# Prefetch of the late modulation weights at the start of layer 0: six staging buffers instead of four, loads and matmuls moved between the input-projection pieces, and a new scratch target for the squares of tile 1

A Trainium2 kernel in raw Bass, reviewed for correctness before it was run.

## The reference

~~~python
import jax
import jax.numpy as jnp
from jax import lax
import numpy as np
D_MODEL = 1024
BATCH = 1
SEQ = 2048
DEPTH = 2
DEC_BATCH = 8
DEC_SEQ = 1
PAST_LEN = 2048
PAGE_SIZE = 128
D_MIX = D_MODEL
A_HEADS = 8
A_KV_HEADS = 2
A_HEAD_DIM = 64
A_GROUP = A_HEADS // A_KV_HEADS
A_WIDTH = A_HEADS * A_HEAD_DIM
KV_WIDTH = A_KV_HEADS * A_HEAD_DIM
WINDOW = 128
BLOCK = 128
ROPE_THETA = 10000.0
B_WIDTH = D_MIX // 4
B_HEAD_DIM = 64
B_HEADS = B_WIDTH // B_HEAD_DIM
DECAY_LORA = 32
AAA_LORA = 32
B_SHIFT = 3 * B_WIDTH + DECAY_LORA + AAA_LORA
LNX_EPS = 1e-5 * 8 ** 2
C_WIDTH = D_MIX - A_WIDTH - B_WIDTH
C_BLOCKS = 4
C_BLOCK_DIM = C_WIDTH // C_BLOCKS
CONV_W = 4
LRU_C = 8.0
EPS = 1e-6
IN_SIZES = (A_WIDTH, KV_WIDTH, KV_WIDTH, A_WIDTH, B_SHIFT, B_WIDTH, C_WIDTH, C_WIDTH)
P_IN = sum(IN_SIZES)
IN_OFFSETS = tuple(int(o) for o in np.cumsum(IN_SIZES)[:-1])
B_OFFSETS = (B_WIDTH, 2 * B_WIDTH, 3 * B_WIDTH, 3 * B_WIDTH + DECAY_LORA)
kernel_name = "hymba_swa_rwkv7_rglru_step"
def rmsnorm(x, g):
    xf = x.astype(jnp.float32)
    xf = xf * lax.rsqrt(jnp.mean(xf * xf, axis=-1, keepdims=True) + EPS)
    return (xf * g.astype(jnp.float32)).astype(x.dtype)
def rope(x, pos):
    half = x.shape[-1] // 2
    inv_freq = ROPE_THETA ** (-jnp.arange(half, dtype=jnp.float32) / half)
    ang = pos.astype(jnp.float32)[:, None] * inv_freq[None, :]
    cos = jnp.cos(ang)[:, None, :]
    sin = jnp.sin(ang)[:, None, :]
    xf = x.astype(jnp.float32)
    x1, x2 = xf[..., :half], xf[..., half:]
    return jnp.concatenate([x1 * cos - x2 * sin, x2 * cos + x1 * sin], axis=-1).astype(x.dtype)
def sink_attention(s, mask, sinks, v, eq):
    sink = sinks.astype(jnp.float32).reshape(A_KV_HEADS, A_GROUP)[:, :, None, None]
    s = jnp.where(mask, s, -jnp.inf)
    m = jnp.maximum(jnp.max(s, axis=-1, keepdims=True), sink)
    p = jnp.exp(s - m)
    denom = jnp.sum(p, axis=-1, keepdims=True) + jnp.exp(sink - m)
    return jnp.einsum(eq, (p / denom).astype(v.dtype), v)
def swa_banded(q, k, v, sinks):
    bsz, t = q.shape[:2]
    nb = t // BLOCK
    qb = q.reshape(bsz, nb, BLOCK, A_KV_HEADS, A_GROUP, A_HEAD_DIM)
    kb = k.reshape(bsz, nb, BLOCK, A_KV_HEADS, A_HEAD_DIM)
    vb = v.reshape(bsz, nb, BLOCK, A_KV_HEADS, A_HEAD_DIM)
    def band(xb):
        prev = jnp.concatenate([jnp.zeros_like(xb[:, :1]), xb[:, :-1]], axis=1)
        return jnp.concatenate([prev, xb], axis=2)
    kk, vv = band(kb), band(vb)
    blk = jnp.arange(nb)[:, None] * BLOCK
    qpos = blk + jnp.arange(BLOCK)[None, :]
    kpos = blk - BLOCK + jnp.arange(2 * BLOCK)[None, :]
    diff = qpos[:, :, None] - kpos[:, None, :]
    mask = (diff >= 0) & (diff <= WINDOW) & (kpos[:, None, :] >= 0)
    s = jnp.einsum("bnqkgd,bnskd->bnkgqs", qb, kk, preferred_element_type=jnp.float32) * (A_HEAD_DIM ** -0.5)
    o = sink_attention(s, mask[None, :, None, None], sinks, vv, "bnkgqs,bnskd->bnqkgd")
    return o.reshape(bsz, t, A_WIDTH)
def swa_cached(q, k, v, k_buf, v_buf, sinks, pos0):
    bsz, t = q.shape[:2]
    w_buf = k_buf.shape[1]
    keys = jnp.concatenate([k_buf.astype(k.dtype), k], axis=1)
    vals = jnp.concatenate([v_buf.astype(v.dtype), v], axis=1)
    qpos = pos0 + jnp.arange(t)
    kpos = jnp.concatenate([pos0 - w_buf + jnp.arange(w_buf), qpos])
    diff = qpos[:, None] - kpos[None, :]
    mask = (diff >= 0) & (diff <= WINDOW)
    qg = q.reshape(bsz, t, A_KV_HEADS, A_GROUP, A_HEAD_DIM)
    s = jnp.einsum("bqkgd,bskd->bkgqs", qg, keys, preferred_element_type=jnp.float32) * (A_HEAD_DIM ** -0.5)
    o = sink_attention(s, mask, sinks, vals, "bkgqs,bskd->bqkgd")
    return o.reshape(bsz, t, A_WIDTH)
def wkv_step(s, inp):
    r, w, k, v, kk, a = inp
    sa = jnp.einsum("bhvk,bhk->bhv", s, -kk)
    s = s * w[:, :, None, :] + sa[..., None] * (kk * a)[:, :, None, :] + v[..., None] * k[:, :, None, :]
    return s, jnp.einsum("bhvk,bhk->bhv", s, r)
def rwkv7_time_mix(p, g, shift_prev, wkv0, lp):
    f32 = jnp.float32
    bsz, t, _ = p.shape
    prev = jnp.concatenate([shift_prev[:, None, :].astype(p.dtype), p[:, :-1]], axis=1)
    xs = p + (prev - p) * lp["rwkv_mu"]
    r, k, v, wd, ad = jnp.split(xs, B_OFFSETS, axis=-1)
    w_log = -jax.nn.softplus(-(lp["rwkv_w0"] + jnp.tanh(wd) @ lp["rwkv_w_up"]).astype(f32)) - 0.5
    decay = jnp.exp(-jnp.exp(w_log))
    a = jax.nn.sigmoid((lp["rwkv_a0"] + ad @ lp["rwkv_a_up"]).astype(f32))
    def heads(z):
        return z.astype(f32).reshape(bsz, t, B_HEADS, B_HEAD_DIM)
    kk = heads(k * lp["rwkv_k_k"])
    kk = kk / jnp.maximum(jnp.sqrt(jnp.sum(kk * kk, axis=-1, keepdims=True)), 1e-12)
    k_mod = k.astype(f32) * (1.0 + (a - 1.0) * lp["rwkv_k_a"])
    rh, wh, kh, vh, ah = heads(r), heads(decay), heads(k_mod), heads(v), heads(a)
    seq = tuple(jnp.moveaxis(z, 1, 0) for z in (rh, wh, kh, vh, kk, ah))
    s_last, y = lax.scan(wkv_step, wkv0.astype(f32), seq)
    y = jnp.moveaxis(y, 0, 1)
    mu = jnp.mean(y, axis=-1, keepdims=True)
    var = jnp.mean(jnp.square(y - mu), axis=-1, keepdims=True)
    yn = ((y - mu) * lax.rsqrt(var + LNX_EPS)).reshape(bsz, t, B_WIDTH)
    yn = yn * lp["rwkv_lnx_w"] + lp["rwkv_lnx_b"]
    bonus = jnp.sum(rh * kh * lp["rwkv_r_k"], axis=-1, keepdims=True) * vh
    out = (yn + bonus.reshape(bsz, t, B_WIDTH)) * jax.nn.silu(g.astype(f32))
    return out.astype(p.dtype), p[:, -1], s_last.astype(wkv0.dtype)
def lru_combine(c1, c2):
    a1, b1 = c1
    a2, b2 = c2
    return a1 * a2, a2 * b1 + b2
def rglru_mix(xc, g, conv_buf, h0, pos0, lp):
    f32 = jnp.float32
    bsz, t, _ = xc.shape
    xpad = jnp.concatenate([conv_buf.astype(xc.dtype), xc], axis=1)
    conv_w = lp["lru_conv_w"]
    u = lp["lru_conv_b"] + xpad[:, 0:t] * conv_w[0]
    for i in range(1, CONV_W):
        u = u + xpad[:, i:i + t] * conv_w[i]
    new_buf = xpad[:, -(CONV_W - 1):]
    ub = u.reshape(bsz, t, C_BLOCKS, C_BLOCK_DIM)
    gr = jax.nn.sigmoid((jnp.einsum("btnd,nde->btne", ub, lp["lru_gate_a_w"]).reshape(bsz, t, C_WIDTH)
                         + lp["lru_gate_a_b"]).astype(f32))
    gi = jax.nn.sigmoid((jnp.einsum("btnd,nde->btne", ub, lp["lru_gate_x_w"]).reshape(bsz, t, C_WIDTH)
                         + lp["lru_gate_x_b"]).astype(f32))
    log_a = -LRU_C * gr * jax.nn.softplus(-lp["lru_lambda"].astype(f32))
    reset = ((pos0 + jnp.arange(t)) == 0)[None, :, None]
    a = jnp.where(reset, 0.0, jnp.exp(log_a))
    mult = jnp.where(reset, 1.0, jnp.sqrt(-jnp.expm1(2.0 * log_a)))
    b = mult * gi * u.astype(f32)
    b = b.at[:, 0].add(a[:, 0] * h0.astype(f32))
    _, h = lax.associative_scan(lru_combine, (a, b), axis=1)
    out = h * jax.nn.silu(g.astype(f32))
    return out.astype(xc.dtype), new_buf, h[:, -1].astype(h0.dtype)
def hybrid_layer(x, c, pos0, k_buf, v_buf, shift_prev, wkv0, conv_buf, h0, lp):
    bsz, t, _ = x.shape
    mod = jax.nn.silu(c) @ lp["w_mod"] + lp["b_mod"]
    shift_m, scale_m, gate_m = jnp.split(mod, 3, axis=-1)
    h = rmsnorm(x, lp["norm_pre"]) * (1.0 + scale_m[:, None]) + shift_m[:, None]
    proj = h @ lp["w_in"]
    qa, ka, va, ga, pb, gb, xc, gc = jnp.split(proj, IN_OFFSETS, axis=-1)
    pos = pos0 + jnp.arange(t)
    q = rope(qa.reshape(bsz, t, A_HEADS, A_HEAD_DIM), pos)
    k = rope(ka.reshape(bsz, t, A_KV_HEADS, A_HEAD_DIM), pos)
    v = va.reshape(bsz, t, A_KV_HEADS, A_HEAD_DIM)
    if k_buf is None:
        ya = swa_banded(q, k, v, lp["attn_sinks"])
        k_new, v_new = k[:, -WINDOW:], v[:, -WINDOW:]
    else:
        ya = swa_cached(q, k, v, k_buf, v_buf, lp["attn_sinks"], pos0)
        k_new, v_new = k, v
    ya = ya * jax.nn.silu(ga)
    yb, shift_new, wkv_new = rwkv7_time_mix(pb, gb, shift_prev, wkv0, lp)
    yc, conv_new, h_new = rglru_mix(xc, gc, conv_buf, h0, pos0, lp)
    y = jnp.concatenate([ya, yb, yc], axis=-1) @ lp["w_out"]
    x = x + gate_m[:, None] * rmsnorm(y, lp["norm_post"])
    return x, (k_new, v_new, shift_new, wkv_new, conv_new, h_new)
def setup_inputs(seed: int = 0) -> dict:
    key = jax.random.key(seed)
    ks = iter(jax.random.split(key, 48))
    def nrm(shape, scale=1.0):
        return scale * jax.random.normal(next(ks), shape, jnp.float32)
    def uni(shape, lo, hi):
        return jax.random.uniform(next(ks), shape, jnp.float32, lo, hi)
    w_buf = min(WINDOW, PAST_LEN)
    lru_a = uni((DEPTH, C_WIDTH), 0.9, 0.999) ** (1.0 / LRU_C)
    return {
        "x_prompt": nrm((BATCH, SEQ, D_MODEL)),
        "x_sample": nrm((DEC_BATCH, DEC_SEQ, D_MODEL)),
        "c_prompt": nrm((BATCH, D_MODEL)),
        "c_sample": nrm((DEC_BATCH, D_MODEL)),
        "cache_swa_k": nrm((DEPTH, DEC_BATCH, w_buf, A_KV_HEADS, A_HEAD_DIM)),
        "cache_swa_v": nrm((DEPTH, DEC_BATCH, w_buf, A_KV_HEADS, A_HEAD_DIM)),
        "state_rwkv_shift": nrm((DEPTH, DEC_BATCH, B_SHIFT)),
        "state_rwkv_wkv": nrm((DEPTH, DEC_BATCH, B_HEADS, B_HEAD_DIM, B_HEAD_DIM), 0.3),
        "state_lru_conv": nrm((DEPTH, DEC_BATCH, CONV_W - 1, C_WIDTH)),
        "state_lru_h": nrm((DEPTH, DEC_BATCH, C_WIDTH), 0.5),
        "norm_pre": 1.0 + nrm((DEPTH, D_MODEL), 0.05),
        "norm_post": 1.0 + nrm((DEPTH, D_MODEL), 0.05),
        "w_mod": nrm((DEPTH, D_MODEL, 3 * D_MODEL), 0.5 * D_MODEL ** -0.5),
        "b_mod": nrm((DEPTH, 3 * D_MODEL), 0.02),
        "w_in": nrm((DEPTH, D_MODEL, P_IN), D_MODEL ** -0.5),
        "w_out": nrm((DEPTH, D_MIX, D_MODEL), D_MIX ** -0.5),
        "attn_sinks": nrm((DEPTH, A_HEADS), 0.5),
        "rwkv_mu": uni((DEPTH, B_SHIFT), 0.0, 1.0),
        "rwkv_w0": uni((DEPTH, B_WIDTH), -6.5, -1.5),
        "rwkv_w_up": nrm((DEPTH, DECAY_LORA, B_WIDTH), 0.1),
        "rwkv_a0": nrm((DEPTH, B_WIDTH), 0.1),
        "rwkv_a_up": nrm((DEPTH, AAA_LORA, B_WIDTH), 0.1),
        "rwkv_k_k": 0.85 + nrm((DEPTH, B_WIDTH), 0.05),
        "rwkv_k_a": 1.0 + nrm((DEPTH, B_WIDTH), 0.05),
        "rwkv_r_k": nrm((DEPTH, B_HEADS, B_HEAD_DIM), 0.1),
        "rwkv_lnx_w": 1.0 + nrm((DEPTH, B_WIDTH), 0.05),
        "rwkv_lnx_b": nrm((DEPTH, B_WIDTH), 0.02),
        "lru_conv_w": nrm((DEPTH, CONV_W, C_WIDTH), CONV_W ** -0.5),
        "lru_conv_b": nrm((DEPTH, C_WIDTH), 0.02),
        "lru_gate_a_w": nrm((DEPTH, C_BLOCKS, C_BLOCK_DIM, C_BLOCK_DIM), C_BLOCK_DIM ** -0.5),
        "lru_gate_a_b": nrm((DEPTH, C_WIDTH), 0.02),
        "lru_gate_x_w": nrm((DEPTH, C_BLOCKS, C_BLOCK_DIM, C_BLOCK_DIM), C_BLOCK_DIM ** -0.5),
        "lru_gate_x_b": nrm((DEPTH, C_WIDTH), 0.02),
        "lru_lambda": jnp.log(lru_a) - jnp.log1p(-lru_a),
    }
def reference(x_prompt, x_sample, c_prompt, c_sample,
              cache_swa_k, cache_swa_v, state_rwkv_shift, state_rwkv_wkv, state_lru_conv, state_lru_h,
              norm_pre, norm_post, w_mod, b_mod, w_in, w_out, attn_sinks,
              rwkv_mu, rwkv_w0, rwkv_w_up, rwkv_a0, rwkv_a_up, rwkv_k_k, rwkv_k_a, rwkv_r_k,
              rwkv_lnx_w, rwkv_lnx_b,
              lru_conv_w, lru_conv_b, lru_gate_a_w, lru_gate_a_b, lru_gate_x_w, lru_gate_x_b, lru_lambda):
    yp, ys = x_prompt, x_sample
    bp = x_prompt.shape[0]
    dt = x_prompt.dtype
    outs_p, outs_s = [], []
    for l in range(DEPTH):
        lp = {
            "norm_pre": norm_pre[l], "norm_post": norm_post[l], "w_mod": w_mod[l], "b_mod": b_mod[l],
            "w_in": w_in[l], "w_out": w_out[l], "attn_sinks": attn_sinks[l],
            "rwkv_mu": rwkv_mu[l], "rwkv_w0": rwkv_w0[l], "rwkv_w_up": rwkv_w_up[l],
            "rwkv_a0": rwkv_a0[l], "rwkv_a_up": rwkv_a_up[l], "rwkv_k_k": rwkv_k_k[l],
            "rwkv_k_a": rwkv_k_a[l], "rwkv_r_k": rwkv_r_k[l],
            "rwkv_lnx_w": rwkv_lnx_w[l], "rwkv_lnx_b": rwkv_lnx_b[l],
            "lru_conv_w": lru_conv_w[l], "lru_conv_b": lru_conv_b[l],
            "lru_gate_a_w": lru_gate_a_w[l], "lru_gate_a_b": lru_gate_a_b[l],
            "lru_gate_x_w": lru_gate_x_w[l], "lru_gate_x_b": lru_gate_x_b[l],
            "lru_lambda": lru_lambda[l],
        }
        yp, st_p = hybrid_layer(
            yp, c_prompt, 0, None, None,
            jnp.zeros((bp, B_SHIFT), dt),
            jnp.zeros((bp, B_HEADS, B_HEAD_DIM, B_HEAD_DIM), dt),
            jnp.zeros((bp, CONV_W - 1, C_WIDTH), dt),
            jnp.zeros((bp, C_WIDTH), dt), lp)
        ys, st_s = hybrid_layer(
            ys, c_sample, PAST_LEN, cache_swa_k[l], cache_swa_v[l],
            state_rwkv_shift[l], state_rwkv_wkv[l], state_lru_conv[l], state_lru_h[l], lp)
        outs_p.append(st_p)
        outs_s.append(st_s)
    swa_k_p, swa_v_p, shift_p, wkv_p, conv_p, h_p = [jnp.stack(z) for z in zip(*outs_p)]
    swa_k_s, swa_v_s, shift_s, wkv_s, conv_s, h_s = [jnp.stack(z) for z in zip(*outs_s)]
    return (yp, ys, swa_k_p, swa_v_p, shift_p, wkv_p, conv_p, h_p,
            swa_k_s, swa_v_s, shift_s, wkv_s, conv_s, h_s)
_drawn_inputs = setup_inputs
def setup_inputs(seed=0):
    import zlib
    import numpy as np
    out = dict(_drawn_inputs(seed))
    spreads = {}
    factors = {'norm_post': 2.876,
     'attn_sinks': 8.0,
     'rwkv_lnx_w': 3.324,
     'rwkv_lnx_b': 8.0,
     'lru_gate_a_b': 8.0,
     'lru_gate_x_b': 6.383}
    for name, (base, spread) in spreads.items():
        noise = np.random.default_rng([zlib.crc32(name.encode()), seed]).standard_normal(out[name].shape)
        drawn = base * np.exp(spread * noise) if base else spread * noise
        out[name] = jnp.asarray(drawn.astype(out[name].dtype))
    for name, factor in factors.items():
        out[name] = (out[name] * factor).astype(out[name].dtype)
    return out
~~~

## The kernel before

This version passed the check below.

Parts that the change does not touch are left out, as marked.

~~~python
from contextlib import ExitStack
import numpy as np
import concourse.bass as bass
from concourse import mybir
ALU = mybir.AluOpType
ACT = mybir.ActivationFunctionType
F32 = mybir.dt.float32
BF16 = mybir.dt.bfloat16
AX_X = mybir.AxisListType.X
P = 128
D = 1024
KC = D // P
SEQ = 2048
NT = SEQ // P
DEPTH = 2
B = 8
HD = 64
HALF = HD // 2
HEADS = 8
KV = 2
CH = 64
NCH = P // CH
PAIRS = 2
U = PAIRS * NCH
LORA = 32
SHIFT = 832
PAST = 2048
SCALE = HD ** -0.5
EPS = 1e-6
LNX_EPS = 64e-5
ROOT_D = float(D) ** 0.5
LRU_C = 8.0
DECAY = float(np.exp(-0.5))
NEG = -1e30
PIN = 2880
C_R, C_K, C_V, C_WA, C_KA, C_VA, C_XC, C_Q, C_GB, C_GC, C_GA = (
    0, 256, 512, 768, 832, 960, 1088, 1344, 1856, 2112, 2368)
COLUMNS_IN = {C_VA: 1728, C_XC: 1472, C_Q: 960}
PRM = {}
# ... lines 40 to 43 left out
NPRM = sum(n for _, n in PRM.values())
CST = {}
for _name, _n in (("ident", 128), ("ones", 128), ("reset", 256), ("mst", 64), ("ms", 64), ("mit", 64)):
    CST[_name] = (sum(n for _, n in CST.values()), _n)
CST_IN = {"ident": 0, "ones": 128, "mst": 256, "ms": 384, "mit": 512, "reset": 640}
NCST = sum(n for _, n in CST.values())
DCST = {}
for _name, _n in (("perm", 128), ("stack", 64), ("rowb", 8), ("cos", 1), ("sin", 1)):
    DCST[_name] = (sum(n for _, n in DCST.values()), _n)
NDCST = sum(n for _, n in DCST.values())
# ... lines 54 to 59 left out
class Link:
# ... lines 61 to 64 left out
    def __call__(self, ins):
        self.k += 1
        ins.then_inc(self.sem, 1)
        self.eng.wait_ge(self.sem, self.base + self.k)
    def end(self):
        assert self.k == self.per, (self.sem, self.k, self.per)
def over(ap, axis, count):
# ... lines 72 to 75 left out
TILE_SEMS = """x_squared x_root xn_ready xT_lo xT_hi hT_lo hT_hi
# ... lines 77 to 85 left out
TILE_STEPS = {"inv_mm": 5, "inv_act": 5, "inv_dve": 5, "q_mm5": 5, "q_dve": 5, "rh_ready": 2, "rh_mm": 2, "u_mm": 2,
              "u_act": 2, "s_ready": 2, "sp_ready": 2}
ACT_SEMS = """kknorm lru_root hT_lo x_squared rk_out wka_out pB_ready q_out xv_out tw_ready sgw_ready a_ready
 exps_ready gbc_out inv_act bt_out gates_ready lru_exps qT_ready ga_copied ga_out exp0 exp1
 u_act pT0_act pT1_act o_squared hT_hi""".split()
PE_SEMS = [k for k in TILE_SEMS + list(TILE_STEPS) if k.endswith("_mm") or k in ("xT_lo", "xT_hi", "q_mm5")]
POOL_SEMS = "x_root y_root o_root pn0 pn1 sp_ready".split()
DVE_SEMS = [k for k in TILE_SEMS + list(TILE_STEPS) if k not in PE_SEMS + ACT_SEMS + POOL_SEMS]
PE_STEPS = """ssq_mm proj_mm perm_mm lora_mm kk_mm lru_mm vb_mm bonus_mm sa_mm s_mm y_mm mean_mm var_mm pt_mm pv_mm o_mm
 ossq_mm""".split()
ACT_STEPS = """root silu tw sig w kknorm gates lru_exps exp lru_root yroot oroot""".split()
DVE_STEPS = """sq ms h proj xs u kksq qrows bonus_in skk bonus s_new neg y lru_t ysq pd var h_new pt ys osq oms""".split()
SAMPLE_SEMS = ("pe", "act", "dve", "x_s", "in_small", "kv_in", "stored")
def AT(step, l):
    steps = next(x for x in (PE_STEPS, ACT_STEPS, DVE_STEPS) if step in x)
    return l * len(steps) + steps.index(step) + 1
DCHUNKS = [(128 * j, 128) for j in range(6)] + [(C_WA, 64), (C_KA, 128)] + [(C_Q + 128 * j, 128) for j in range(4)] + \
    [(C_XC, 128), (C_XC + 128, 128), (C_VA, 128), (C_GB, 128), (C_GB + 128, 128), (C_GC, 128), (C_GC + 128, 128)] + \
    [(C_GA + 128 * j, 128) for j in range(4)]
DGROUPS = ((C_R, 512, (0, 1, 2, 3)), (C_V, 448, (4, 5, 6, 7)), (C_Q, 512, (8, 9, 10, 11)), (C_VA, 384, (14, 12, 13)),
           (C_GB, 512, (15, 16, 17, 18)), (C_GA, 512, (19, 20, 21, 22)))
MODG = 3 * D // 512
MROW, MFOLD = (1, 2, 4, 6, 8, 10), (3, 5, 7, 9, 11, 12)
CG = 32
WIN_PIECES = (("win_rk", C_R, 512), ("win_wka", C_WA, 192), ("win_wka", C_VA, 128), ("win_v", C_V, 256),
              ("win_gb", C_GB, 512), ("win", C_XC, 256), ("win", C_Q, 512), ("win", C_GA, 512))
NWM = 6
HEADG = 2 * D // 512
ROWS = HEADG + len(DGROUPS) + 2
LATE = (4, 5, 0, 1)
DVE_X = 11
POOL_T = 3
DVE_T, DVE_L, DVE_D = 22, 14, 48
def program(nc, d):
    with ExitStack() as ctx:
        def sb(name, shape, dt=F32):
            return ctx.enter_context(nc.sbuf_tensor(name, shape, dt))
        def sem(name):
            return ctx.enter_context(nc.semaphore(name))
        Win = sb("w_in", [P, KC, PIN])
        Wout = sb("w_out", [P, KC, D])
        prm = sb("prm", [P, DEPTH, NPRM])
        cst = sb("cst", [P, NCST])
        lora = sb("lora", [2 * LORA, 2 * P])
        gatew = sb("gatew", [P, 2, P])
        gxs = sb("gxs", [P, 2])
        mod = sb("mod", [P, 24, 1 + B])
        gs = sb("gs", [P, KC, 1 + B])
# ... lines 134 to 141 left out
        xa = sb("xa", [P, D])
        hT = sb("hT", [P, KC, 2, P])
        stA = sb("stA", [P, 512])
        stBC = sb("stBC", [P, 2, 4, P])
        qk = sb("qk", [P, 640])
        rope = sb("rope", [P, 64])
# ... lines 148 to 152 left out
        RA = sb("RA", [P, 2048])
        RB = sb("RB", [P, 1024])
# ... lines 155 to 159 left out
        KB = sb("kb", [P, 2, 512])
        eye = sb("eye", [P, CH])
        Vst = sb("Vst", [P, U, HD])
        G = sb("G", [P, 2, 512])
        Q = sb("Q", [P, U, CH])
        RH = sb("RH", [P, PAIRS, HD])
        Ub = sb("Ub", [P, PAIRS, HD])
        S = sb("S", [P, 2, PAIRS, HD])
# ... lines 168 to 178 left out
        NW = W1[:, 0:2, :].rearrange("p w (u c) -> p w u c", c=CH)
        KR, BK = (KB[:, k, :].rearrange("p (u w c) -> p u w c", w=2, c=CH) for k in range(2))
# ... lines 181 to 195 left out
        PT = RB[:, :].rearrange("p (f s q) -> p f s q", f=2, q=P)
# ... lines 197 to 199 left out
        L = {k: sem("l_" + k) for k in (
# ... lines 201 to 224 left out
        dT1 = W2[:, :, :].rearrange("p a b -> p (a b)")
        dSw = hT[:, 0:4, :, :].rearrange("p k w t -> p (k w t)")
        dsq = stA[:, 0:64].rearrange("p (c b) -> p c b", b=B)
        dhp = Q[:, :, :].rearrange("p u c -> p (u c)").rearrange("p (k b) -> p k b", b=CG)
# ... lines 229 to 234 left out
        dg64 = stA[:, 393:457]
        cpad, cnext = (v.rearrange("p a t -> p (a t)").rearrange("p (k b) -> p k b", b=CG) for v in (yT[:, 6:8, :], xs[:, 4:6, :]))
        ysp = yT[:, 4:6, :].rearrange("p a t -> p (a t)").rearrange("p (k b) -> p k b", b=CG)
        ys = ysp[:, :, 0:B]
        PTd = yT[:, 1, 0:64]
        Pnd = yT[:, 2, 0:64]
        Vnd = yT[:, 3, :]
        kkr = bonv[:, :]
        def dcon(name):
            o, n = DCST[name]
            return dcst[:, o:o + n]
        wmod = [v.rearrange("p (k c) -> p k c", c=P) for v in (
            RA[:, 0:1024], RA[:, 1024:2048], W1[:, :, :].rearrange("p a b -> p (a b)"),
            W2[:, :, :].rearrange("p a b -> p (a b)"), xr, RB[:, :])]
        flat = lambda v: v.rearrange("p (k c) -> p k c", c=P)
        wnext = [flat(xa[:, :]), hT[:, :, 0, :], flat(RA[:, 0:1024]), flat(KB[:, :, :].rearrange("p a b -> p (a b)")),
                 hT[:, :, 1, :], flat(RB[:, :])]
        hrow = [qk[:, 0:512], stA[:, :]]
        x2 = KB[:, :, :].rearrange("p a b -> p (a b)")
        wmod_in = [L["wmod%d" % b] for b in range(NWM)]
        def par(l, name, rows=P):
            o, n = PRM[name]
            return prm[0:rows, l, o:o + n]
        def con(name):
            o, n = CST[name]
            return cst[:, o:o + n]
        ident = con("ident")
        ones = con("ones")
        rowbuf = [hT[:, 2 * b:2 * b + 2, :, :].rearrange("p k w t -> p (k w t)") for b in range(2)]
        srow = [xs[:, 0:4, :].rearrange("p k t -> p (k t)"), qk[:, 0:512]]
        mrow = [W1[:, 2 * h:2 * h + 2, :].rearrange("p a b -> p (a b)") for h in range(2)]
        PS = {k: ctx.enter_context(nc.psum_tensor(k, [P, 512], F32))
              for k in ("G0", "G1", "M0", "M1", "M2", "M3", "M4", "M5")}
        G0, G1, M0, M1, M2, M3, M4, M5 = PS["G0"], PS["G1"], PS["M0"], PS["M1"], PS["M2"], PS["M3"], PS["M4"], PS["M5"]
        HB = (M5, M2)
        MB = (M0, M1, G0, M2, M0, M1)
        GP = ((M5, M0), (M1, M2))
        block = ctx.enter_context(nc.Block())
        @block.sync
        def _(sp):
            sp.sem_inc(L["y_out"], 16)
            sp.sem_inc(L["state"], 16)
            sp.dma_start(cT[:, :, :], d["cT"]).then_inc(L["c_in"], 16)
            def load_w_mod(l, q):
                if q >= NWM:
                    sp.wait_ge(L["mod_mm"], l * 24 + (q - NWM + 1))
                sp.dma_start(wmod[q % NWM], d["w_mod"][l, q]).then_inc(wmod_in[q % NWM], 16)
            def load_w_in(l):
                for name, col, width in WIN_PIECES:
                    c = COLUMNS_IN[col] if col in COLUMNS_IN else col
                    sp.dma_start(Win[:, :, col:col + width], d["w_in"][l][:, :, c:c + width]).then_inc(L[name], 16)
                    if l == 0 and name == "win_gb":
                        for q in range(4 * HEADG, 24):
                            b = LATE[q % 4]
                            sp.wait_ge(L["mod_mm"], 4 * HEADG + max(q - 4 * HEADG - 3, 0))
                            sp.dma_start(wmod[b], d["w_mod"][0, q]).then_inc(wmod_in[b], 16)
            for q in range(NWM - 1):
                load_w_mod(0, q)
            sp.dma_start(cst[:, 0:2 * P], d["cst"][:, 0:2 * P]).then_inc(L["const"], 16)
            sp.dma_start(qk[:, 0:384], d["masks"]).then_inc(L["const"], 16)
            for l in range(DEPTH):
                src = d["x_prompt"] if l == 0 else d["x_mid"]
                dst = d["y_prompt"] if l == DEPTH - 1 else d["x_mid"]
                def rows(x, i):
                    return x[bass.ds(i * P, P), :]
                def load_x(i):
                    sp.dma_start(xa[:, :], rows(src, i)).then_inc(L["x_in"], 16)
                def load_rope(i, n):
                    sp.wait_ge(s["rope_ready"], BEFORE(n))
                    sp.dma_start(rope[:, :], d["rope"][i]).then_inc(L["rope_in"], 16)
                def residual_and_store(i, n):
                    sp.wait_ge(s["y_mm"], DONE(n))
                    sp.dma_start(xr, rows(src, i)).then_inc(L["xr_in"], 16)
                    sp.wait_ge(s["o_ready"], DONE(n))
                    sp.dma_start(rows(dst, i), ob).then_inc(L["y_out"], 16)
                def load_next(q):
                    if q >= NWM:
                        sp.wait_ge(L["mod_mm"], 24 + (q - NWM + 1))
                    sp.dma_start(wnext[q % NWM], d["w_mod"][1, q]).then_inc(wmod_in[q % NWM], 16)
                def load_x2(x):
                    sp.dma_start(x2, x).then_inc(L["x2_in"], 16)
                mixed = l < DEPTH - 1
                if l == 0:
# ... lines 318 to 321 left out
                    sp.dma_start(xsT[:, :, :], d["x_s"]).then_inc(smp["x_s"], 16)
                    for q in range(NWM - 1, 4 * HEADG):
                        load_w_mod(0, q)
                if l == 0:
# ... lines 326 to 335 left out
                if mixed:
# ... lines 337 to 353 left out
                    sp.dma_start(rows(dst, m), ob).then_inc(L["y_out"], 16)
                    sp.wait_ge(L["mod_mm"], 48)
                else:
                    residual_and_store(NT - 1, l * NT + NT - 1)
# ... lines 358 to 392 left out
        def _(pe):
# ... lines 394 to 396 left out
            def T(out, in_, rows=P):
                return nc.tensor.transpose(out, in_, ident[0:rows, 0:rows])
            def fill(out, H, col, width, ks):
                for k in ks:
                    last = mm(out[:, 0:width], H[:, k, :], Win[:, k, col:col + width], start=k == 0, stop=k == KC - 1)
                return last
            def channels(out, H, col, width):
                for k in range(KC):
                    last = mm(out[0:width, :], Win[:, k, col:col + width], H[:, k, :], start=k == 0, stop=k == KC - 1)
                return last
            def column_groups(out, lhs, rhs):
                for k in range(KC):
                    c = CG * (k % 4)
                    last = mm(out[c:c + CG, :], lhs[:, k, :], rhs(k), start=k < 4, stop=k >= 4)
                return last
            for l in range(DEPTH):
                def to_channels(buf, row, out, rows, chunks):
                    pe.wait_ge(L["row_out"], row + 1)
                    for start, width, column in chunks:
                        last = mm(out[0:width, column:column + rows], buf[:, start:start + width],
                                  fold[:, 0:rows], start=True, stop=True)
                    return last
                def mod_channels(g):
                    return to_channels(rowbuf[g % 2], g, M0, 1 + B, [(P * j, P, 9 * (4 * g + j)) for j in range(4)])
                def mod_chunks(*qs):
                    for q in qs:
                        g, j = q // 4, q % 4
                        pe.wait_ge(wmod_in[q % NWM], (5, 5, 3, 3, 4, 4)[q % NWM] * 16 + (q // NWM + 1) * 16)
                        column_groups(MB[g][:, P * j:P * j + P], cnext, lambda k: wnext[q % NWM][:, k, :])\
                            .then_inc(L["mod_mm"], 1)
                def mod_fold(g):
                    pe.wait_ge(L["mod_act"], 3 + MROW[g])
                    for j in range(4):
                        last = mm(MB[g][:, 9 * j:9 * j + 9], mrow[g % 2][:, P * j:P * j + P], fold[:, 0:1 + B], start=True,
                                  stop=True)
                    last.then_inc(L["modT_mm"], 1)
                mixed = l < DEPTH - 1
                if l == 0:
                    pe.wait_ge(L["padded"], 1)
                    pe.wait_ge(L["layer_end"], 1)
                    for q in range(4 * HEADG):
                        pe.wait_ge(wmod_in[q % NWM], (q // NWM + 1) * 16)
                        g, j = q // 4, q % 4
                        column_groups((G0, G1)[g % 2][:, P * j:P * j + P], cpad, lambda k: wmod[q % NWM][:, k, :])\
                            .then_inc(L["mod_mm"], 1)
                        if j == 3 and g > 0:
                            mod_channels(g - 1)
                    mod_channels(HEADG - 1).then_inc(L["modT_mm"], 1)
                    pe.wait_ge(L["const"], 32)
                def late_chunks():
                    for q in range(4 * HEADG, 24):
                        b = LATE[q % 4]
                        pe.wait_ge(wmod_in[b], ((3, 3, 3, 3, 2, 2)[b] + (q - 4 * HEADG) // 4 + 1) * 16)
                        column_groups((M5 if q < 20 else M4)[:, P * (q % 4):P * (q % 4) + P], cpad, lambda k: wmod[b][:, k, :])\
                            .then_inc(L["mod_mm"], 1)
                def late_folds():
                    for g in range(2):
                        pe.wait_ge(L["mod_act"], 2)
                        for j in range(4):
                            last = mm(M5[:, 36 * g + 9 * j:36 * g + 9 * j + 9], hrow[g][:, P * j:P * j + P], fold[:, 0:1 + B],
                                      start=True, stop=True)
                        last.then_inc(L["modT_mm"], 1)
                def post_gain():
                    pe.wait_ge(L["gpc"], l + 2)
                    for k in range(KC):
                        last = mm(GP[l][k // 4][:, P * (k % 4):P * (k % 4) + P],
                                  gpc[:, k, 0:1].to_broadcast([P, P]), ident, start=True, stop=True)
                    last.then_inc(L["gp_mm"], 1)
                def x_lo(m):
                    pe.wait_ge(s["xn_ready"], DONE(m))
                    pe.wait_ge(s["rk_out"], BEFORE(m))
                    for k in range(4):
# ... lines 469 to 507 left out
                def tile(n, b, ahead, next2):
# ... lines 509 to 611 left out
                    pe.wait_ge(s["qT_ready"], DONE(n))
                    scores(0, M3, M4).then_inc(s["s0_mm"], 1)
                    multiply(5)
                    def probs(j, ma, mb):
# ... lines 616 to 681 left out
                    pe.wait_ge(s["pn0"], DONE(n))
                    probs(0, M3, M4).then_inc(s["pT0_mm"], 1)
                    solve(1)
                    pe.wait_ge(s["pn1"], DONE(n))
# ... lines 686 to 722 left out
                    pe.wait_ge(L["wout"], (l + 1) * 16)
                    project(0, M5).then_inc(s["o0_mm"], 1)
                    if ahead:
                        front(n + 1)
# ... lines 727 to 732 left out
                    if fused:
# ... lines 734 to 736 left out
                        mod_chunks(12, 13)
                    project(1, M4).then_inc(s["o1_mm"], 1)
                    if fused:
                        mod_chunks(14, 15)
                        mod_fold(2)
                        pe.wait_ge(L["mod_act"], 3 + MFOLD[0])
                        mod_chunks(16, 17, 18, 19)
                        mod_fold(3)
                        pe.wait_ge(L["mod_act"], 3 + MFOLD[1])
                        mod_chunks(20, 21, 22, 23)
                        mod_fold(4)
                        mod_fold(5)
                if l == 0:
                    x_lo(0)
                    x_hi(0)
                pe.wait_ge(L["win_rk"], (l + 1) * 16)
                fill_rk(l * NT, hT[:, :, 0, :])
                if l > 0:
                    post_gain()
                pe.wait_ge(L["win_wka"], (l + 1) * 32)
                fill_wka(l * NT, hT[:, :, 0, :])
                if l > 0:
                    pe.wait_ge(L["gp_out"], l + 1)
                pe.wait_ge(L["win_v"], (l + 1) * 16)
                fill_v(l * NT, hT[:, :, 0, :])
                if l == 0:
                    late_chunks()
                front(l * NT)
                if l == 0:
                    late_folds()
                pe.wait_ge(L["win_gb"], (l + 1) * 16)
                for j in range(4):
                    last = channels(M4[:, P * j:P * j + P], hT[:, :, 0, :], C_GB + P * j, P)
                last.then_inc(L["g0_mm"], 1)
                if l == 0:
                    pe.wait_ge(s["sgw_ready"], DONE(0))
                    post_gain()
                pe.wait_ge(L["win"], (l + 1) * 48)
                with pe.Fori(0, NT // 2 - 1) as i:
                    tile(l * NT + 2 * i, 0, True, True)
                    tile(l * NT + 2 * i + 1, 1, True, True)
                tile(l * NT + NT - 2, 0, True, False)
                tile(l * NT + NT - 1, 1, False, False)
                one = con("reset")[:, 1:2].to_broadcast([P, P])
                pe.wait_ge(s["o1_mm"], BEFORE((l + 1) * NT))
                pe.wait_ge(smp["dve"], AT("h", l))
                def proj_channels(g):
                    first, _, chunks = DGROUPS[g]
                    return to_channels(srow[g % 2], HEADG + l * (ROWS - HEADG) + g, M1, B, [(DCHUNKS[j][0] - first, DCHUNKS[j][1], B * j) for j in chunks])
                for g, (col, width, _) in enumerate(DGROUPS):
                    if mixed and g == 1:
                        pe.wait_ge(L["mod_act"], 3 + MFOLD[5])
                    column_groups((G1, G0)[g % 2][:, 0:width], dhp, lambda k: Win[:, k, col:col + width])\
                        .then_inc(L["row_mm"], 1)
                    if g > 0:
                        proj_channels(g - 1)
                proj_channels(len(DGROUPS) - 1).then_inc(smp["pe"], 1)
                pe.wait_ge(smp["dve"], AT("proj", l))
                mm(M5[:, 0:5 * B], dcon("perm"), pj[:, 7:12, :], start=True, stop=True).then_inc(smp["pe"], 1)
                pe.wait_ge(smp["act"], AT("tw", l))
                for k in range(2):
# ... lines 798 to 815 left out
                pe.wait_ge(smp["dve"], AT("bonus_in", l))
                mm(M5[:, 64:80], ones, dq2[:, :], start=True, stop=True).then_inc(smp["pe"], 1)
                pe.wait_ge(smp["dve"], AT("skk", l))
                pe.wait_ge(smp["act"], AT("gates", l))
# ... lines 820 to 843 left out
                mm(M1[0:8, 0:64], dcon("rowb")[0:64, :], dg64[0:64, :], start=True, stop=True)
                T(M5[:, 0:64], Pd[0:64, 0:P], 64).then_inc(smp["pe"], 1)
                pe.wait_ge(smp["dve"], AT("pt", l))
                mm(M2[:, 0:64], Vnd[0:8, :], Pnd[0:8, :], start=True, stop=False, skip_group_check=True)
# ... lines 848 to 867 left out
        def _(act):
            for name in ACT_SEMS:
                act.sem_inc(s[name], TILE_STEPS.get(name, 1))
            A = nc.scalar.activation
# ... lines 872 to 893 left out
            act.wait_ge(L["const"], 32)
            A(mkprev[:, :, :], qk[:, 0:256].rearrange("p (a b) -> p a b", a=2), ACT.Copy).then_inc(L["act_head"], 1)
            A(mk[:, P:2 * P], qk[:, 256:384], ACT.Copy).then_inc(L["act_head"], 1)
            for l in range(DEPTH):
                def x_square(m, junk, i):
                    if i == 1:
                        act.wait_ge(L["x2_in"], (l + 1) * 16)
                    else:
                        act.wait_ge(L["x_in"], (m + 1 - l if i == 0 else m - l) * 16)
                    A(junk, (x2 if i == 1 else xa[:, :]).rearrange("p (k t) -> p k t", k=KC), ACT.Square, accum_out=small[:, 0:1])\
                        .then_inc(s["x_squared"], 1)
# ... lines 905 to 916 left out
                def copy_rk(m):
                    act.wait_ge(s["rk_mm"], DONE(m))
                    act.wait_ge(s["carried"], BEFORE(m))
                    A(pB[:, 0:4, 1:P + 1], G0[:, :].rearrange("p (c t) -> p c t", c=4), ACT.Copy).then_inc(s["rk_out"], 1)
                def copy_wka(m):
                    act.wait_ge(s["wka_mm"], DONE(m))
                    A(qk[:, 512:640], M0[:, 64:192], ACT.Copy)
                    A(wab[:, :], M0[:, 0:64], ACT.Copy).then_inc(s["wka_out"], 1)
                    act.wait_ge(s["window_moved"], BEFORE(m))
                    A(Vt[:, 1, :], M0[:, 192:320], ACT.Copy)
                def copy_v(m):
                    act.wait_ge(s["waT_mm"], DONE(m))
                    A(pB[0:64, 6, 1:P + 1], M1[0:64, 256:256 + P], ACT.Copy)
                    act.wait_ge(s["v_mm"], DONE(m))
                    A(pB[:, 4:6, 1:P + 1], G1[:, 0:256].rearrange("p (c t) -> p c t", c=2), ACT.Copy).then_inc(s["pB_ready"], 1)
                def low_rank(m):
                    act.wait_ge(s["xs_ready"], DONE(m))
                    A(tw[0:32, :], xs[0:32, 6, :], ACT.Tanh)
                    A(tw[32:64, :], xs[32:64, 6, :], ACT.Copy).then_inc(s["tw_ready"], 1)
                def late_copy():
                    act.wait_ge(L["modT_mm"], 3)
                    A(modr[:, 16:24, :], M5[:, 0:72].rearrange("p (q b) -> p q b", q=8), ACT.Copy).then_inc(L["mod_act"], 1)
                def decays(m, between=None):
                    act.wait_ge(s["lora_mm"], DONE(m))
# ... lines 941 to 958 left out
                def mod_row(g):
                    act.wait_ge(L["mod_mm"], 24 + 4 * (g + 1))
                    A(mrow[g % 2], MB[g][:, :], ACT.Copy).then_inc(L["mod_act"], 1)
                def mod_copy(g):
                    act.wait_ge(L["modT_mm"], 3 + (g + 1))
                    A(modr[:, 4 * g:4 * g + 4, :], MB[g][:, 0:36].rearrange("p (q b) -> p q b", q=4), ACT.Copy)\
                        .then_inc(L["mod_act"], 1)
                def tile(n, b, ahead, next2):
                    if ahead:
# ... lines 968 to 986 left out
                    act.wait_ge(s["q_mm"], DONE(n))
                    A(qk[:, 0:512], G0[:, :], ACT.Copy).then_inc(s["q_out"], 1)
                    def power(level):
                        act.wait_ge(s["inv_mm"], STEP(n, level, 5))
# ... lines 991 to 995 left out
                        A(NW[half[0], w:], M0[half[0], 256 * w:512].rearrange("p (w u c) -> p w u c", u=U, c=CH),
                          ACT.Copy).then_inc(s["inv_act"], 1)
                    power(1)
                    act.wait_ge(s["btT_mm"], DONE(n))
# ... lines 1000 to 1015 left out
                    A(kT[:, P:2 * P], M3[:, 0:P], ACT.Copy)
                    A(qT[:, :, :], M4[:, :].rearrange("p (c t) -> p c t", c=4), ACT.Copy).then_inc(s["qT_ready"], 1)
                    act.wait_ge(s["lru_t"], DONE(n))
                    A(lth, lth, ACT.Sqrt).then_inc(s["lru_root"], 1)
# ... lines 1020 to 1047 left out
                    act.wait_ge(s["pT0_mm"], DONE(n))
                    A(PT[:, 0, :, :], M3[:, :].rearrange("p (k q) -> p k q", k=4), ACT.Copy).then_inc(s["pT0_act"], 1)
                    solved(1)
                    act.wait_ge(s["ga_copied"], DONE(n))
# ... lines 1052 to 1055 left out
                    else:
                        act.wait_ge(s["gbc_out"], BEFORE(n))
                        A(stBC[:, 1], stBC[:, 1], ACT.Silu).then_inc(s["ga_out"], 1)
                        A(yT[:, 4:6, :], yT[:, 4:6, :], ACT.Silu)
                    act.wait_ge(s["pT1_mm"], DONE(n))
                    act.wait_ge(s["pv0_mm"], DONE(n))
                    A(PT[:, 0, :, :], M0[:, :].rearrange("p (k q) -> p k q", k=4), ACT.Copy).then_inc(s["pT1_act"], 1)
                    act.wait_ge(s["gbc_mm"], DONE(n))
                    if b == 0:
                        A(stBC[:, 0, 2:4, :], second[:, 0], ACT.Silu).then_inc(s["ga_out"], 1)
                        last = A(stBC[:, 1, 2:4, :], second[:, 1], ACT.Copy)
                    else:
# ... lines 1068 to 1085 left out
                    act.wait_ge(s["o0_mm"], DONE(n))
                    A(RB[:, 0:512] if ahead else stB, M5[:, :], ACT.Square, accum_out=small[:, 3:4])
                    if ahead:
                        decays(n + 1)
                    else:
                        act.wait_ge(smp["dve"], AT("ms", l))
                        A(dr2[:, :], dr1[:, :], ACT.Sqrt).then_inc(smp["act"], 1)
# ... lines 1093 to 1095 left out
                    act.wait_ge(s["o1_mm"], DONE(n))
                    A(RB[:, 512:1024] if ahead else qk[:, 0:512], M4[:, :], ACT.Square, accum_out=small[:, 4:5]).then_inc(s["o_squared"], 1)
                    if fused:
                        mod_row(3)
                        mod_copy(2)
                        mod_row(4)
                        mod_copy(3)
                        mod_row(5)
                        mod_copy(4)
                        mod_copy(5)
                if l == 0:
                    x_square(0, hT[:, :, 1, :], 0)
                    act.wait_ge(L["mod_out"], 1)
                    act.wait_ge(L["zeros"], 1)
                    h_lo(0, hT[:, :, 0, :])
                    h_hi(0, hT[:, :, 0, :])
                    for k in range(DEPTH):
                        act.wait_ge(L["sp1"], k + 1)
                        A(spc[:, k, 1, :], spc[:, k, 0, :], ACT.Exp, scale=-1.0).then_inc(L["sp2"], 1)
                        act.wait_ge(L["sp1"], k + 1)
                        act.wait_ge(L["sp3"], 2 * k + 1)
                        A(spc[:, k, 5, :], spc[:, k, 2, :], ACT.Ln).then_inc(L["sp2"], 1)
                copy_rk(l * NT)
                x_square(l * NT + 1, hT[:, :, 1, :], 1)
                copy_wka(l * NT)
                copy_v(l * NT)
                if l == 0:
                    for g, m in enumerate((M5, M4)):
                        act.wait_ge(L["mod_mm"], 20 + 4 * g)
                        A(hrow[g], m[:, :], ACT.Copy).then_inc(L["mod_act"], 1)
                low_rank(l * NT)
                decays(l * NT, late_copy if l == 0 else None)
                with act.Fori(0, NT // 2 - 1) as i:
                    tile(l * NT + 2 * i, 0, True, True)
                    tile(l * NT + 2 * i + 1, 1, True, True)
                tile(l * NT + NT - 2, 0, True, False)
                tile(l * NT + NT - 1, 1, False, False)
                act.wait_ge(s["o_ready"], DONE(l * NT + NT - 1))
                for out, carry in ((d["k_p"], kT[:, 0:P]), (d["v_p"], Vt[:, 0, :]), (d["shift_p"], pB[:, :, 0]),
                                   (d["wkv_p"], S[:, 0, :, :]), (d["conv_p"], xcb[:, :, 0:3]), (d["h_p"], hcar[:, :])):
                    act.dma_start(out[l], carry, allow_slow_non_contiguous=out is d["shift_p"]).then_inc(L["state"], 16)
                act.wait_ge(smp["dve"], AT("proj", l))
                A(dsg[:, :, :], pj[:, 15:23, :], ACT.Silu).then_inc(smp["act"], 1)
                act.wait_ge(smp["dve"], AT("xs", l))
                A(dtw[0:32, :], dx[0:32, 6, :], ACT.Tanh)
                A(dtw[32:64, :], dx[32:64, 6, :], ACT.Copy).then_inc(smp["act"], 1)
                act.wait_ge(smp["pe"], AT("lora_mm", l))
                for p in range(PAIRS):
                    A(dw[:, p, :], M0[:, B * p:B * p + B], ACT.Sigmoid, bias=par(l, "w0")[:, p:p + 1])
                    last = A(da[:, p, :], M1[:, B * p:B * p + B], ACT.Sigmoid, bias=par(l, "a0")[:, p:p + 1])
# ... lines 1146 to 1150 left out
                act.wait_ge(smp["pe"], AT("lru_mm", l))
                for i, (r, o) in enumerate(zip(half, (M3, G1))):
                    x = half[1 - i]
                    for c in range(2):
# ... lines 1155 to 1172 left out
                if mixed:
                    act.wait_ge(L["mod_mm"], 48)
                    x_square((l + 1) * NT, hT[:, :, 1, :], -1)
                    act.wait_ge(L["mod_out"], 2)
# ... lines 1177 to 1183 left out
        def _(pool):
# ... lines 1185 to 1192 left out
            for l in range(DEPTH):
# ... lines 1194 to 1229 left out
                if l == 0:
                    pool.wait_ge(L["prm"], 32 + 128 + 48)
                    pool.wait_ge(L["mod_act"], 3)
                    tt(mod[:, 16:24, :], modr[:, 16:24, :], over(par(0, "bmod")[:, 16:24], 2, 9), ALU.add).then_inc(L["gpc"], 1)
                    pool.wait_ge(L["gpc"], 1)
# ... lines 1235 to 1240 left out
        def _(dve):
# ... lines 1242 to 1286 left out
            for l in range(DEPTH):
                if l == 0:
                    x_mean(0)
                    for g in range(HEADG):
                        dve.wait_ge(L["mod_mm"], 4 * (g + 1))
                        cp(rowbuf[g % 2], (G0, G1)[g % 2][:, :]).then_inc(L["row_out"], 1)
                    dve.wait_ge(L["modT_mm"], 1)
# ... lines 1294 to 1298 left out
                if l == 0:
                    for k in range(DEPTH):
                        lam = par(k, "lam")
                        ll(ts(spc[:, k, 10, :], lam, -1.0, None, ALU.mult))
                        tt(spc[:, k, 0, :], lam, spc[:, k, 10, :], ALU.max).then_inc(L["sp1"], 1)
                        dve.wait_ge(L["sp2"], 2 * k + 1)
                        ll(ts(spc[:, k, 2, :], spc[:, k, 1, :], 1.0, None, ALU.add))
# ... lines 1306 to 1381 left out
                def tile(n, b, ahead, next2):
# ... lines 1383 to 1517 left out
                    dve.wait_ge(s["pT0_mm"], DONE(n))
                    cp(PT[:, 1, :, :], M4[:, :].rearrange("p (k q) -> p k q", k=4)).then_inc(s["pT0_dve"], 1)
                    dve.wait_ge(s["pT1_mm"], DONE(n))
                    dve.wait_ge(s["pv0_mm"], DONE(n))
# ... lines 1522 to 1540 left out
                    tt(yT[:, 0:4, :], G1[:, :].rearrange("p (c t) -> p c t", c=4),
                       stBC[:, b], ALU.mult).then_inc(s["yA_ready"], 1)
                    cp(kT[:, 0:P], kT[:, P:2 * P])
                    cp(Vt[:, 0, :], Vt[:, 1, :])
# ... lines 1545 to 1578 left out
                dve.wait_ge(L["g0_mm"], l + 1)
                cp(stBC[:, 0], M4[:, :].rearrange("p (c t) -> p c t", c=4)).then_inc(L["g0_out"], 1)
                if l == 0:
                    gains()
# ... lines 1583 to 1589 left out
                for g, (_, width, _) in enumerate(DGROUPS):
                    dve.wait_ge(L["row_mm"], l * (ROWS - HEADG) + (g + 1))
                    cp(srow[g % 2][:, 0:width], (G1, G0)[g % 2][:, 0:width]).then_inc(L["row_out"], 1)
                dve.wait_ge(smp["in_small"], (l + 1) * 64)
# ... lines 1594 to 1687 left out
                if mixed:
                    dve.wait_ge(L["mod_act"], 3 + MFOLD[5])
                    modulation(l + 1)
                    cleared(l + 1)
# ... lines 1692 to 1699 left out
                for h in range(2):
                    dve.wait_ge(L["row_mm"], l * (ROWS - HEADG) + (len(DGROUPS) + h + 1))
                    cp(srow[h], (G0, G1)[h][:, :]).then_inc(L["row_out"], 1)
                dve.wait_ge(smp["pe"], AT("o_mm", l))
# ... lines 1704 to 1715 left out
def _lay_out(inp):
# ... lines 1717 to 1737 left out
    dsink = np.concatenate([np.tile(sinks, (1, B)), np.zeros((DEPTH, 64), f)], axis=1)[:, :, None]
# ... lines 1739 to 1768 left out
    reset = np.tile((np.arange(256) % CH != 0).astype(f), (P, 1))
# ... lines 1770 to 1783 left out
    a["dcst"] = np.concatenate([perm, np.tile(np.eye(HD, dtype=f), (2, 1)), rowb, cos[PAST, i % HALF][:, None],
                                (sin[PAST, i % HALF] * sign)[:, None]], axis=1)
    return {k: np.ascontiguousarray(v, dtype=f) for k, v in a.items()}
_OUTS = {
# ... lines 1788 to 1791 left out
def kernel(**inputs):
# ... lines 1793 to 1796 left out
    d = {k: nc.dram_tensor("in_" + k, v.shape, F32, kind="ExternalInput").ap() for k, v in arrays.items()}
    d.update({k: nc.dram_tensor("out_" + k, v, F32, kind="ExternalOutput").ap() for k, v in _OUTS.items()})
    d["x_mid"] = nc.dram_tensor("x_mid", (SEQ, D), F32, kind="Internal").ap()
# ... lines 1800 to 1820 left out
~~~

## The change

The last eight chunks of layer 0's modulation weights are to arrive earlier, so that their matmuls fill gaps in the first tile's input projections. Six staging buffers are used instead of four: five of the `wmod` buffers and the second half of `hT`. Six chunks are fetched before `win_v` and two after `win_gb`, and the PE consumes them in two groups of four around `fill_v`. The squares of tile 1 now go to `stBC` as junk, which leaves the `hT` half free for a weight chunk.

~~~diff
--- before.py
+++ after.py
@@ -111,9 +111,9 @@
               ("win_gb", C_GB, 512), ("win", C_XC, 256), ("win", C_Q, 512), ("win", C_GA, 512))
 NWM = 6
 HEADG = 2 * D // 512
 ROWS = HEADG + len(DGROUPS) + 2
-LATE = (4, 5, 0, 1)
+LATE = (4, 5, 0, 1, 2, 3)
 DVE_X = 11
 POOL_T = 3
 DVE_T, DVE_L, DVE_D = 22, 14, 48
 def program(nc, d):
@@ -249,8 +249,10 @@
         flat = lambda v: v.rearrange("p (k c) -> p k c", c=P)
         wnext = [flat(xa[:, :]), hT[:, :, 0, :], flat(RA[:, 0:1024]), flat(KB[:, :, :].rearrange("p a b -> p (a b)")),
                  hT[:, :, 1, :], flat(RB[:, :])]
         hrow = [qk[:, 0:512], stA[:, :]]
+        wlate = wmod[0:3] + [hT[:, :, 1, :]] + wmod[4:6]
+        junk2 = stBC[:, :, :, :].rearrange("p a c t -> p (a c) t")
         x2 = KB[:, :, :].rearrange("p a b -> p (a b)")
         wmod_in = [L["wmod%d" % b] for b in range(NWM)]
         def par(l, name, rows=P):
             o, n = PRM[name]
@@ -278,17 +280,21 @@
             def load_w_mod(l, q):
                 if q >= NWM:
                     sp.wait_ge(L["mod_mm"], l * 24 + (q - NWM + 1))
                 sp.dma_start(wmod[q % NWM], d["w_mod"][l, q]).then_inc(wmod_in[q % NWM], 16)
+            def load_late(first, end):
+                for i in range(first, end):
+                    b = LATE[i % 6]
+                    sp.wait_ge(L["mod_mm"], 4 * HEADG + max(i - 5, 0))
+                    sp.dma_start(wlate[b], d["w_mod"][0, 4 * HEADG + i]).then_inc(wmod_in[b], 16)
             def load_w_in(l):
                 for name, col, width in WIN_PIECES:
                     c = COLUMNS_IN[col] if col in COLUMNS_IN else col
                     sp.dma_start(Win[:, :, col:col + width], d["w_in"][l][:, :, c:c + width]).then_inc(L[name], 16)
+                    if l == 0 and col == C_VA:
+                        load_late(0, 6)
                     if l == 0 and name == "win_gb":
-                        for q in range(4 * HEADG, 24):
-                            b = LATE[q % 4]
-                            sp.wait_ge(L["mod_mm"], 4 * HEADG + max(q - 4 * HEADG - 3, 0))
-                            sp.dma_start(wmod[b], d["w_mod"][0, q]).then_inc(wmod_in[b], 16)
+                        load_late(6, 8)
             for q in range(NWM - 1):
                 load_w_mod(0, q)
             sp.dma_start(cst[:, 0:2 * P], d["cst"][:, 0:2 * P]).then_inc(L["const"], 16)
             sp.dma_start(qk[:, 0:384], d["masks"]).then_inc(L["const"], 16)
@@ -420,9 +426,9 @@
                     return to_channels(rowbuf[g % 2], g, M0, 1 + B, [(P * j, P, 9 * (4 * g + j)) for j in range(4)])
                 def mod_chunks(*qs):
                     for q in qs:
                         g, j = q // 4, q % 4
-                        pe.wait_ge(wmod_in[q % NWM], (5, 5, 3, 3, 4, 4)[q % NWM] * 16 + (q // NWM + 1) * 16)
+                        pe.wait_ge(wmod_in[q % NWM], 64 + (q // NWM + 1) * 16)
                         column_groups(MB[g][:, P * j:P * j + P], cnext, lambda k: wnext[q % NWM][:, k, :])\
                             .then_inc(L["mod_mm"], 1)
                 def mod_fold(g):
                     pe.wait_ge(L["mod_act"], 3 + MROW[g])
@@ -442,13 +448,14 @@
                         if j == 3 and g > 0:
                             mod_channels(g - 1)
                     mod_channels(HEADG - 1).then_inc(L["modT_mm"], 1)
                     pe.wait_ge(L["const"], 32)
-                def late_chunks():
-                    for q in range(4 * HEADG, 24):
-                        b = LATE[q % 4]
-                        pe.wait_ge(wmod_in[b], ((3, 3, 3, 3, 2, 2)[b] + (q - 4 * HEADG) // 4 + 1) * 16)
-                        column_groups((M5 if q < 20 else M4)[:, P * (q % 4):P * (q % 4) + P], cpad, lambda k: wmod[b][:, k, :])\
+                def late_chunks(g):
+                    for j in range(4):
+                        i = 4 * g + j
+                        b = LATE[i % 6]
+                        pe.wait_ge(wmod_in[b], ((3, 3, 3, 3, 2, 2)[b] + i // 6 + 1) * 16)
+                        column_groups((M5, M4)[g][:, P * j:P * j + P], cpad, lambda k: wlate[b][:, k, :])\
                             .then_inc(L["mod_mm"], 1)
                 def late_folds():
                     for g in range(2):
                         pe.wait_ge(L["mod_act"], 2)
@@ -756,12 +763,14 @@
                 pe.wait_ge(L["win_wka"], (l + 1) * 32)
                 fill_wka(l * NT, hT[:, :, 0, :])
                 if l > 0:
                     pe.wait_ge(L["gp_out"], l + 1)
+                else:
+                    late_chunks(0)
                 pe.wait_ge(L["win_v"], (l + 1) * 16)
                 fill_v(l * NT, hT[:, :, 0, :])
                 if l == 0:
-                    late_chunks()
+                    late_chunks(1)
                 front(l * NT)
                 if l == 0:
                     late_folds()
                 pe.wait_ge(L["win_gb"], (l + 1) * 16)
@@ -1115,16 +1124,19 @@
                         act.wait_ge(L["sp1"], k + 1)
                         act.wait_ge(L["sp3"], 2 * k + 1)
                         A(spc[:, k, 5, :], spc[:, k, 2, :], ACT.Ln).then_inc(L["sp2"], 1)
                 copy_rk(l * NT)
-                x_square(l * NT + 1, hT[:, :, 1, :], 1)
+                x_square(l * NT + 1, junk2, 1)
                 copy_wka(l * NT)
                 copy_v(l * NT)
+                def late_row(g):
+                    act.wait_ge(L["mod_mm"], 20 + 4 * g)
+                    A(hrow[g], (M5, M4)[g][:, :], ACT.Copy).then_inc(L["mod_act"], 1)
                 if l == 0:
-                    for g, m in enumerate((M5, M4)):
-                        act.wait_ge(L["mod_mm"], 20 + 4 * g)
-                        A(hrow[g], m[:, :], ACT.Copy).then_inc(L["mod_act"], 1)
+                    late_row(0)
                 low_rank(l * NT)
+                if l == 0:
+                    late_row(1)
                 decays(l * NT, late_copy if l == 0 else None)
                 with act.Fori(0, NT // 2 - 1) as i:
                     tile(l * NT + 2 * i, 0, True, True)
                     tile(l * NT + 2 * i + 1, 1, True, True)
~~~

## The check

The check is the build for the chip, then a run in the instruction-level simulator with its race detector on. The run must end, and the outputs must be finite and agree with the reference within bounds. The ways it can end:

A. it passes
B. a data race: two accesses to the same memory (SBUF, PSUM or DRAM) that nothing orders, a PSUM bank conflict among them
C. a semaphore race: a wait that different increments can meet, or an increment or clear that is not ordered with a wait and can change what the wait sees
D. deadlock or hang: instructions wait on each other for ever, whether the build finds the cycle, the simulator stops, or the run times out
E. NaN or inf turns up in an output or on the way
F. wrong values: finite, but they differ from the reference by more than the check allows
G. a read of memory that was never written or still holds another tile's data, or an access out of bounds
H. the build refuses the kernel: no space, an operand or instruction that the hardware rules do not allow, or a check of the builder such as low-precision accumulation
I. the chip stops the program with an error

## The review, before the run

**DMA counts per buffer: safe.** The head loads chunks 0 to 15 over six buffers, so buffers 0–3 receive three loads and buffers 4–5 two. This matches `(3, 3, 3, 3, 2, 2)`. The late chunks go to 4, 5, 0, 1, 2, 3, 4, 5, so `i // 6 + 1` is right. Every buffer then ends at 4 × 16 = 64, and the new wait `64 + (q // NWM + 1) * 16` fits layer 1.

**Reuse of buffers 4 and 5: safe.** Chunk i=6 waits for `mod_mm` ≥ 17 and i=7 for ≥ 18. These are the completions of late chunks 0 and 1, so two loads are never in flight on one of these semaphores.

**Progress: safe.** `late_chunks(0)` needs chunks 0–3, which are queued right after the `C_VA` piece. It runs before the PE waits on `win_v`. The SP's waits for 17 and 18 are met by `late_chunks(0)`. On ACT, `late_row(0)` needs 20. `low_rank` needs `xs_ready`, which follows `copy_v`. `late_row(1)` needs 24, which the PE reaches before `front`. `late_folds` still sees `mod_act` = 2.

**PSUM M5 and M4.** M5 is filled earlier than before, but only after `fill_rk` and `fill_wka`. The visible copies of the wka and v results use M0, M1 and G1. No conflict is visible.

**`junk2` in `stBC`.** The shape is [P, 8, 128], as needed. The DVE first writes `stBC[:, 0]` after `g0_mm`, which lies behind `wka_out` and therefore behind the ACT square. In layer 1 ACT has already waited for `o_ready` of the last tile. This looks safe as far as the shown aliases go.

**W1 (`wlate[2]`).** It is newly occupied until late chunk 4 is consumed after `fill_v`. Its visible uses, `NW` and `mrow`, come later. Some users are in omitted lines, so a little doubt remains.

**`hT[:, :, 1, :]` (`wlate[3]`): the least trusted place.** The same memory holds the head's row buffers: `rowbuf = [hT[:, 2 * b:2 * b + 2, :, :] ...]`. `rowbuf[0]` covers k = 0–1 and `rowbuf[1]` covers k = 2–3, both halves each. The new DMA writes half 1 for all eight k, so it overlaps both.

The only visible order on that DMA (i=5) is `sp.wait_ge(L["mod_mm"], 4 * HEADG + max(i - 5, 0))`, which is 16. The value 16 is posted by the column groups of q=15. At that moment:

- The PE has yet to run `mod_channels(2)`, issued after q=15, which reads `rowbuf[0]`. It then runs `mod_channels(3)`, which reads `rowbuf[1]`.
- The DVE's last copy, `cp(rowbuf[g % 2], ...)` with g=3, itself waits for `mod_mm` ≥ 16 and only then writes `rowbuf[1]`.
- The DVE's g=2 copy waits for 12. The PE first acquires that `row_out` value in `mod_channels(2)`, so it is not in the history of the 16th increment either.

The SP and the DVE are thus released by the same increment and write overlapping bytes of `hT[:, 2:4, 1, :]`. The PE reads those bytes too. The Win DMAs queued ahead make a real collision late and perhaps unlikely, but queue position is not an order. The Trainium skill page "DMA: Bandwidth & Descriptors" says that only a completion semaphore orders transfers.

The old late buffers did not alias `rowbuf`, so 16 was enough for them. This one needs `modT_mm` ≥ 1. The ACT writes to `hT[:, :, 0, :]` have that order through `mod_out`; the SP does not show it. An unshown SP wait on `modT_mm` or on `row_out` with the folds would close the gap, and the old code had no need of one.

The other users of that half are ordered. The tile-0 square appears to precede the row buffers through `x_mean(0)`. Tile 1's h should follow PE transposes issued after the late chunks.

**Numerics** are unchanged: same chunks, same accumulation, same folds.

Chances: A 17%, B 74%, C 2%, D 2%, E 1%, F 2%, G 1%, H 1%, I 0%.

Forecast: B

## The result

The version failed with a data race.

~~~text
RaceCondition: Single-core race (core 0)
WRITE(hT) without proper synchronization with prior op READ(hT) which is PE instruction #138, but this WRITE is only synchronized with PE instructions through #136. The current op is SDMA packets on HWDGE queue of SP (qSPDynamicHW) engines 0,1,2,3,4,5,6,7,8,9,10,11,12,13,14,15 (#31 on engine 0).
Prior Instruction I-516 :  PE Matmult out=[dt.float32@M0_set+81:[[512, 128], [1, 9]]] in=[dt.float32@fold_set:[[32, 128], [1, 9]], dt.float32@hT_set+128:[[2048, 128], [1, 128]]] start_tensor_calc=True stop_tensor_calc=True tile_size=(128, 128) tile_position=(0, 0) 
Current Instruction I-103 :  SP DMACopy wait:S[l_mod_mm]>=16 out=[dt.float32@hT_set+128:[[2048, 128], [256, 8], [1, 128]]] in=[dt.float32@in_w_mod_set+2752512:[[128, 1024], [1, 1], [1, 128]]] queue=qSPDynamicHW mode=Copy oob_is_err=True cce_op=AluOpType.bypass single_packet=False ant_dge_precooked=False  update:S[l_wmod3]+=16
~~~

## The repair

A later version passed the same check. Against the failing version:

~~~diff
--- before.py
+++ after.py
@@ -279,18 +279,20 @@
             sp.dma_start(cT[:, :, :], d["cT"]).then_inc(L["c_in"], 16)
             def load_w_mod(l, q):
                 if q >= NWM:
                     sp.wait_ge(L["mod_mm"], l * 24 + (q - NWM + 1))
                 sp.dma_start(wmod[q % NWM], d["w_mod"][l, q]).then_inc(wmod_in[q % NWM], 16)
             def load_late(first, end):
                 for i in range(first, end):
                     b = LATE[i % 6]
                     sp.wait_ge(L["mod_mm"], 4 * HEADG + max(i - 5, 0))
+                    if b == 3:
+                        sp.wait_ge(L["modT_mm"], 1)
                     sp.dma_start(wlate[b], d["w_mod"][0, 4 * HEADG + i]).then_inc(wmod_in[b], 16)
             def load_w_in(l):
                 for name, col, width in WIN_PIECES:
                     c = COLUMNS_IN[col] if col in COLUMNS_IN else col
                     sp.dma_start(Win[:, :, col:col + width], d["w_in"][l][:, :, c:c + width]).then_inc(L[name], 16)
                     if l == 0 and col == C_VA:
                         load_late(0, 6)
                     if l == 0 and name == "win_gb":
                         load_late(6, 8)
~~~

## Why

**The fault.** The change places the fourth late buffer in the second half of `hT`: `wlate = wmod[0:3] + [hT[:, :, 1, :]] + wmod[4:6]`. During the head of layer 0 its k=0 to k=3 part is also in use as `rowbuf = [hT[:, 2 * b:2 * b + 2, :, :] ...]`. The load into it waits only for `sp.wait_ge(L["mod_mm"], 4 * HEADG + max(i - 5, 0))`. `LATE` gives buffer 3 at i=5, so the wait is 16 + 0 = 16, which is the `wait:S[l_mod_mm]>=16` in the message.

**The DMA in the message.** Its source offset is 2752512. One chunk holds 128 × 1024 = 131072 elements, so this is chunk 21, or 16 + 5. The destination `hT_set+128:[[2048, 128], [256, 8], [1, 128]]` is half 1 of all eight k.

**The read in the message.** Its output is `M0_set+81`. `mod_channels` writes at column `9 * (4 * g + j)`, so 81 means g=2, j=1. It reads `rowbuf[0]` from offset 128 to 255, which is `hT[:, 0, 1, :]`. That is exactly the k=0 part of the DMA's destination.

**Why 136 and 138.** Each of the 16 head chunks is eight matmuls in `column_groups`, 128 in all. `mod_channels(0)` follows q=7 and `mod_channels(1)` follows q=11, four matmuls each. The matmul that posts the 16th `mod_mm` increment is therefore number 136. After it, `if j == 3 and g > 0:` issues `mod_channels(2)`: j=0 is 137 and j=1 is 138. Matmul 137 reads half 0 only, so 138 is the first conflict. A wait for 16 vouches for the PE through 136 and for nothing later.

By the same code, `mod_channels(3)` reads `rowbuf[1]` later still. The DVE copy with g=3 waits for the same 16 before it writes `rowbuf[1]`. These overlap the DMA as well. The message names one pair, the PE read.

**The repair.** `if b == 3:` with `sp.wait_ge(L["modT_mm"], 1)` holds this one DMA until `mod_channels(HEADG - 1).then_inc(L["modT_mm"], 1)` has completed. That matmul comes last among the readers of `rowbuf`, after `mod_channels(2)` in PE order. It also stands behind `pe.wait_ge(L["row_out"], row + 1)` with row=3, which covers all four DVE copies. Both kinds of conflict are ordered, so this is a cure and not a silenced check. Among i = 0 to 7 only i=5 has b=3, so no other load is delayed by its own wait.

The wait adds no cycle that the shown lines reveal. `modT_mm` reaches 1 through the DVE's row copies and through head chunks whose loads must be issued before `load_late`, since the old wait for 16 already needs them; the call of `load_w_in` itself is in lines left out. The old wait for 16 stays and is implied by the new one at i=5.

**Unrelated lines.** The repair leaves `junk2`, the new `64 + (q // NWM + 1) * 16`, the split of `late_chunks` and `late_row` as they were, and the version passes. They are not the fault. Moving the tile-1 square to `junk2` is what keeps ACT from writing the half while the weights sit there.

**Not settled.** Whether the tool would also have reported the DVE copies is not run. What orders the tile-0 square, which writes the same half, lies in lines left out; the passing run shows only that it is ordered after the repair.

## On a chip

The hazard is real in principle, since nothing orders the DMA's write after the PE's reads and an early landing would put weights into layer 0's modulation rows. By the code, five chunks of 512 KiB stand ahead of it on the same queue after the same wait, and the Trainium skill's "DMA: Bandwidth & Descriptors" says that descriptors start in ring order, so the PE would probably have finished first. That is an estimate of timing, not run on a chip.

## The review in hindsight

The forecast was right, and the review named the pair that the tool reported. The deciding step was to set the new buffer beside its old uses, "The same memory holds the head's row buffers", and then to ask what the value 16 vouches for: "The PE has yet to run `mod_channels(2)`, issued after q=15, which reads `rowbuf[0]`." It also named the order that was missing, "This one needs `modT_mm` ≥ 1", which is the wait the repair adds.

Two small points. Its summary put the DVE's g=3 copy first, which by the code is a conflict too; the report was the PE read in `mod_channels(2)`, and counting the matmuls and the `rowbuf` offsets would have picked out the j=1 matmul. Its remark on queue position used a page's rule about DMAs ordered against other DMAs, while the conflict lies between a DMA and compute engines; the missing semaphore edge in the code was argument enough.

## What to carry to other kernels

When a staging buffer moves to other memory, list every alias of the new memory and derive the load's wait again from the last reader and last writer there on every engine that uses it; a count that was enough for the old buffer proves nothing for the new one. A wait on a compute engine's semaphore covers that engine at most through the instruction that posts that count. Work issued right after it, such as a fold that reads a copy of the result, is still open, so check that the wait reaches an increment posted by the last consumer or by a later compute instruction on each engine, directly or through another engine's wait.
